# A change to a kernel

A Trainium2 kernel in raw Bass. Each change is traced through the code before it is run; then its result is given, and at the end why.

## The inputs

From the reference program:

~~~python
D_MODEL = 1024
BATCH = 1
SEQ = 256
DEPTH = 1
DEC_BATCH = 1
DEC_SEQ = 32
PAST_LEN = 256
CHUNK = 64
Q_BLOCK = 128
ATT_WIDTH = D_MODEL // 2
HEAD_DIM = 64
N_HEADS = ATT_WIDTH // HEAD_DIM
IDX_HEADS = 8
IDX_DIM = 64
TOPK_MAX = 256
POOL_WIDTH = D_MODEL - ATT_WIDTH
POOL_WINDOWS = (2, 4, 8, 16)
POOL_GROUPS = 4
POOL_GROUP_WIDTH = POOL_WIDTH // POOL_GROUPS
POOL_PAST = 15
N_EXPERTS = 32
TOP_K = 4
D_FF = D_MODEL
SWIGLU_LIMIT = 7.0
SWIGLU_ALPHA = 1.702
LN_EPS = 1e-5
DEEPNORM_ALPHA = (2 * DEPTH) ** 0.25
DEEPNORM_BETA = (8 * DEPTH) ** -0.25
Q_OFF = 0
K_OFF = Q_OFF + N_HEADS * HEAD_DIM
V_OFF = K_OFF + HEAD_DIM
QI_OFF = V_OFF + HEAD_DIM
KI_OFF = QI_OFF + IDX_HEADS * IDX_DIM
WI_OFF = KI_OFF + IDX_DIM
U_OFF = WI_OFF + IDX_HEADS
IN_COLS = U_OFF + POOL_WIDTH
kernel_name = "hymba_dsa_pool_moe_deepnorm_stream"
_drawn_inputs = setup_inputs
def setup_inputs(seed: int = 0) -> dict:
    key = jax.random.key(seed)
    ks = jax.random.split(key, 24)
    f32 = jnp.float32
    nrm = lambda k, shape: jax.random.normal(k, shape, f32)
    w_in = nrm(ks[7], (DEPTH, D_MODEL, IN_COLS)) * D_MODEL ** -0.5
    w_in = w_in.at[:, :, V_OFF:QI_OFF].multiply(DEEPNORM_BETA)
    return {
        'x_prompt': nrm(ks[0], (BATCH, SEQ, D_MODEL)),
        'x_sample': nrm(ks[1], (DEC_BATCH, DEC_SEQ, D_MODEL)),
        'cache_k': nrm(ks[2], (DEPTH, DEC_BATCH, PAST_LEN, HEAD_DIM)),
        'cache_v': nrm(ks[3], (DEPTH, DEC_BATCH, PAST_LEN, HEAD_DIM)),
        'cache_kidx': nrm(ks[4], (DEPTH, DEC_BATCH, PAST_LEN, IDX_DIM)),
        'state_pool': nrm(ks[5], (DEPTH, DEC_BATCH, POOL_PAST, POOL_WIDTH)),
        'ln0_g': 1.0 + 0.02 * nrm(ks[6], (D_MODEL,)),
        'ln0_b': 0.02 * nrm(ks[8], (D_MODEL,)),
        'w_in': w_in,
        'w_o': nrm(ks[9], (DEPTH, D_MODEL, D_MODEL)) * (D_MODEL ** -0.5) * DEEPNORM_BETA,
        'pool_w': nrm(ks[10], (DEPTH, POOL_GROUPS, POOL_GROUP_WIDTH, POOL_GROUP_WIDTH)) * POOL_GROUP_WIDTH ** -0.5,
        'pool_scale': 1.0 + 0.02 * nrm(ks[11], (DEPTH, POOL_WIDTH)),
        'ln1_g': 1.0 + 0.02 * nrm(ks[12], (DEPTH, D_MODEL)),
        'ln1_b': 0.02 * nrm(ks[13], (DEPTH, D_MODEL)),
        'w_router': nrm(ks[14], (DEPTH, D_MODEL, N_EXPERTS)) * D_MODEL ** -0.5,
        'b_router': 0.01 * nrm(ks[15], (DEPTH, N_EXPERTS)),
        'w1': nrm(ks[16], (DEPTH, N_EXPERTS, D_MODEL, 2 * D_FF)) * D_MODEL ** -0.5,
        'b1': 0.01 * nrm(ks[17], (DEPTH, N_EXPERTS, 2 * D_FF)),
        'w2': nrm(ks[18], (DEPTH, N_EXPERTS, D_FF, D_MODEL)) * (D_FF ** -0.5) * DEEPNORM_BETA,
        'b2': 0.01 * nrm(ks[19], (DEPTH, N_EXPERTS, D_MODEL)),
        'ln2_g': 1.0 + 0.02 * nrm(ks[20], (DEPTH, D_MODEL)),
        'ln2_b': 0.02 * nrm(ks[21], (DEPTH, D_MODEL)),
    }
def setup_inputs(seed=0):
    import zlib
    import numpy as np
    out = dict(_drawn_inputs(seed))
    spreads = {}
    factors = {'pool_scale': 3.45,
     'b_router': 3.426,
     'b1': 8.0,
     'b2': 8.0,
     'ln2_g': 2.946,
     'ln2_b': 2.749}
    for name, (base, spread) in spreads.items():
        noise = np.random.default_rng([zlib.crc32(name.encode()), seed]).standard_normal(out[name].shape)
        drawn = base * np.exp(spread * noise) if base else spread * noise
        out[name] = __import__('jax').numpy.asarray(drawn.astype(out[name].dtype))
    for name, factor in factors.items():
        out[name] = (out[name] * factor).astype(out[name].dtype)
    return out
~~~

## The kernel

This version passes the check below. Parts that the changes do not touch are left out, as marked.

~~~python
from contextlib import ExitStack
import concourse.bass as bass
from concourse import mybir
F32 = mybir.dt.float32
F32R = mybir.dt.float32r
BF16 = mybir.dt.bfloat16
I32 = mybir.dt.int32
U32 = mybir.dt.uint32
ALU = mybir.AluOpType
ACT = mybir.ActivationFunctionType
AX = mybir.AxisListType.X
P = 128
CHUNK = 64
HEAD_DIM = 64
N_HEADS = 8
POOL_PAST = 15
WINDOWS = (2, 4, 8, 16)
TOP_K = 4
LIMIT = 7.0
SWIGLU_ALPHA = 1.702
LN_EPS = 1e-5
RESIDUAL = 2.0 ** 0.25
HIDDEN_KEY = -1.0e30
TAKEN = -3.0e38
BLK = 64
def encoder_kernel(nc, ins, outs):
# ... lines 27 to 30 left out
    S, D = x_prompt.shape[1:]
    TS = x_sample.shape[1]
    PAST = cache_k.shape[2]
    NE = w_router.shape[2]
    F = w2.shape[2]
    IN = w_in.shape[2]
    KT = D // P
    TOK = S + TS
    NT = 3
    TOKP = NT * P
    tiles = [(0, P, P), (P, P, 2 * P), (S, TS, PAST + TS)]
    topk = [min(256, S // 4)] * 2 + [min(256, (PAST + TS) // 4)]
    assert (S, TS, D, F, PAST, KT) == (2 * P, 32, 1024, 1024, 2 * P, 8)
    K_OFF = N_HEADS * HEAD_DIM
    QI_OFF = K_OFF + 2 * HEAD_DIM
    KI_OFF = QI_OFF + N_HEADS * HEAD_DIM
    U_OFF = KI_OFF + HEAD_DIM + N_HEADS
    KW = HEAD_DIM + N_HEADS
    LAST_BLK = -(-TOK // BLK)
    SLOT = 2 * 2 * F
    NSLOT = 6
    UW = POOL_PAST + S + POOL_PAST + TS
    U_S = POOL_PAST + S
    with ExitStack() as ctx:
        def sb(name, shape, dt=F32):
            return ctx.enter_context(nc.sbuf_tensor(name, shape, dt))
        def sem(name):
            return ctx.enter_context(nc.semaphore(name))
        ring = sb("ring", [P, NSLOT, SLOT])
        area = sb("area", [P, KT * IN])
        rows = sb("rows", [P, NT, D])
        tokT = sb("tokT", [P, KT, TOK])
        lnb = sb("lnb", [P, 2, D])
# ... lines 64 to 66 left out
        w_router_sb = sb("w_router_sb", [P, KT, NE])
        b_router_sb = sb("b_router_sb", [P, NE])
        pool_scale_sb = sb("pool_scale_sb", [P, 4])
        giveT = sb("giveT", [P, TOKP], F32R)
        y_sb = sb("y_sb", [P, D], F32R)
        ident = sb("ident", [P, P])
        iota_slot = sb("iota_slot", [P, LAST_BLK * BLK])
        iota_exp = sb("iota_exp", [P, NE])
        before = sb("before", [P, P], BF16)
        ones_b = sb("ones_b", [P, P], BF16)
        same_exp = sb("same_exp", [3 * NE, NE + 1])
# ... lines 78 to 83 stand in the diff
        std = sb("std", [P, NT])
        rstd = sb("rstd", [P, NT])
        w_idx = sb("w_idx", [P, NT, N_HEADS])
        max8 = sb("max8", [P, NT, 8])
        row_max = sb("row_max", [P, NT, N_HEADS])
        neg_max = sb("neg_max", [P, NT, N_HEADS])
        row_sum = sb("row_sum", [P, NT, N_HEADS])
        row_inv = sb("row_inv", [P, NT, N_HEADS])
# ... lines 92 to 103 left out
        chosen_b = sb("chosen_b", [P, NT, NE], BF16)
        gate_w = sb("gate_w", [P, NT, NE + 1])
        place = sb("place", [P, NT, NE + 1])
        blocks_f = sb("blocks_f", [1, 3, NE])
        blocks_i = sb("blocks_i", [1, 2, NE], I32)
        w_o_sb = area[:, 0:KT * D].rearrange("p (k n) -> p k n", k=KT)
        out_acc = area[:, KT * D:KT * D + NT * D].rearrange("p (t n) -> p t n", t=NT)
        sums_a = area[:, KT * D:KT * D + 4 * UW].rearrange("p (g n) -> p g n", g=4)
# ... lines 112 to 145 stand in the diff
        pick = carve(area, NT * 2 * BLK).rearrange("p (t h s) -> p t h s", t=NT, h=2)
        g_sb = carve(area, F // 2)
        u_sb = carve(area, F // 2)
        sig_sb = carve(area, F // 2)
        h_sb = carve(area, F // 2)
        hT = carve(area, 4 * P).rearrange("p (c h s) -> p c h s", c=4, h=2)
        x_xT = carve(area, KT * BLK).rearrange("p (k s) -> p k s", k=KT)
        x_pick = carve(area, NT * 2 * BLK).rearrange("p (t h s) -> p t h s", t=NT, h=2)
        x_giveT = carve(area, TOKP)
        x_y = carve(area, D // 2)
        assert used[0] <= KT * D
        ps = ctx.enter_context(nc.psum_tensor("ps", [P, 8, 512], F32))
        ps_gu = ps[:, 0:2, :]
        ps_x = ps[:, 2, :].rearrange("p (k s) -> p k s", k=KT)
        ps_hT = ps[:, 3, :]
        ps_y = ps[:, 4, :]
        ps_c = ps[:, 5:7, :]
        ps_g = ps[:, 7, 0:TOKP + 1]
        x_ps_g = ps[:, 3, 0:TOKP + 1]
        zero_rows = sem("zero_rows")
        ident0 = sem("ident0")
        before0 = sem("before0")
        same0 = sem("same0")
# ... lines 169 to 175 stand in the diff
        small_in = sem("small_in")
        state_in = sem("state_in")
        w_o_in = sem("w_o_in")
        w_in_slot = [sem(f"w_slot{s}") for s in range(NSLOT)]
        bias_in = sem("bias_in")
        bias_left = sem("bias_left")
        bias_ready = sem("bias_ready")
        rows_out = sem("rows_out")
        final_out = sem("final_out")
        dve_step = sem("dve_step")
        var_ready = sem("var_ready")
        std_ready = sem("std_ready")
        ln_done = sem("ln_done")
        tokT_ps = sem("tokT_ps")
        tokT_sb = sem("tokT_sb")
        proj_ps = sem("proj_ps")
# ... lines 192 to 196 left out
        idx_ps = sem("idx_ps")
        idx_relu = sem("idx_relu")
        idx_used = sem("idx_used")
# ... lines 200 to 202 left out
        stateT_ps = sem("stateT_ps")
        stateT_sb = sem("stateT_sb")
        poolmm_ps = sem("poolmm_ps")
# ... lines 206 to 261 left out
        def broadcast_row(ap):
            return ap.rearrange("(a n) -> a n", a=1).partition_broadcast(P) if len(ap.shape) == 1 \
                else ap.partition_broadcast(P)
        w1_v = w1[0].rearrange("e (p k) n -> e p (k n)", k=KT)
        w2_v = w2[0].rearrange("e (h p c) n -> e h p (c n)", h=2, c=4)
        w1_t = ring[:, 0:4, :].rearrange("p s (k n) -> p (s k) n", k=2)
        w2_t = ring[:, 4:6, :].rearrange("p s (c n) -> p s c n", c=4)
        x_views = [x_prompt[0].rearrange("(t p) d -> p t d", p=P), x_sample[0]]
        order = [(KI_OFF, KW)] + [(QI_OFF + P * i, P) for i in range(4)] + [(K_OFF, P)] \
            + [(P * i, P) for i in range(4)] + [(U_OFF + P * i, P) for i in range(4)]
        chunk_of = [0] * 5 + [1] * 5 + [2] * 4
        chunks = [(QI_OFF, U_OFF), (0, QI_OFF), (U_OFF, IN)]
        w_in_sb, at = [], 0
        for a, b in chunks:
            w_in_sb.append(area[:, at:at + KT * (b - a)].rearrange("p (j n) -> p j n", j=KT))
            at += KT * (b - a)
        assert KT * (U_OFF - 0) >= KT * D
        def proj_bank(i):
            return 4 + (i % 4 if i < 10 else i % 2)
        def qk_bank(h):
            return ps[:, h % 3, :]
# ... lines 283 to 293 stand in the diff
                    for part in range(3):
# ... lines 295 to 300 stand in the diff
                                 cache_k[0, 0].rearrange("(c p) d -> p c d", p=P)).then_inc(cache_in, 16)
                    sp.dma_start(cache_rows[:, :, HEAD_DIM:P],
                                 cache_kidx[0, 0].rearrange("(c p) d -> p c d", p=P)).then_inc(cache_in, 16)
                    sp.dma_start(cache_vr[:, :, :],
                                 cache_v[0, 0].rearrange("(c p) d -> p c d", p=P)).then_inc(cache_in, 16)
                    sp.dma_start(state_rows[:, :], state_pool[0, 0]).then_inc(state_in, 16)
            sp.dma_start(pool_w_sb[:, :, :], pool_w[0].rearrange("g c d -> c g d")).then_inc(small_in, 16)
            sp.dma_start(pool_scale_sb[:, :], pool_scale[0].rearrange("(g p) -> p g", p=P),
                         allow_slow_non_contiguous=True).then_inc(small_in, 16)
            sp.dma_start(w_router_sb[:, :, :], w_router[0].rearrange("(p j) n -> p j n", j=KT)).then_inc(small_in, 16)
            sp.dma_start(b_router_sb[:, :], b_router[0].partition_broadcast(P)).then_inc(small_in, 16)
            for s in range(2):
                sp.dma_start(ring[:, s, :], w1_v[0, :, s * SLOT:(s + 1) * SLOT]).then_inc(w_in_slot[s], 16)
# ... lines 314 to 321 stand in the diff
                    sp.dma_start(dram[0, 0, t * P:(t + 1) * P, :],
# ... lines 323 to 338 stand in the diff
            sp.dma_start(lnb[:, 0, :], ln2_g[0].partition_broadcast(P)).then_inc(ln_in[2], 16)
            sp.dma_start(lnb[:, 1, :], ln2_b[0].partition_broadcast(P)).then_inc(ln_in[2], 16)
            with sp.Fori(1, NE) as e:
                for s in range(4):
                    sp.wait_ge(slot_free[s], e)
                    sp.dma_start(ring[:, s, :], w1_v[bass.ds(e, 1), :, s * SLOT:(s + 1) * SLOT]
                                 .rearrange("e p n -> p (e n)")).then_inc(w_in_slot[s], 16)
                for h in range(2):
                    sp.wait_ge(slot_free[4 + h], e)
                    sp.dma_start(ring[:, 4 + h, :], w2_v[bass.ds(e, 1), h]
                                 .rearrange("e p n -> p (e n)")).then_inc(w_in_slot[4 + h], 16)
        @block.gpsimd
        def _(pool):
            nc.gpsimd.memset(rows[:, 2, :], 0.0).then_inc(zero_rows, 1)
            nc.gpsimd.memset(ident[:, :], 0.0).then_inc(ident0, 1)
            pool.wait_ge(ident0, 1)
            nc.gpsimd.affine_select(out=ident[:, :], in_=ident[:, :], compare_op=ALU.not_equal, fill=1.0, base=0,
# ... lines 356 to 358 left out
            nc.gpsimd.affine_select(out=before[:, :], in_=before[:, :], compare_op=ALU.is_ge, fill=1.0, base=0,
# ... lines 360 to 363 left out
            nc.gpsimd.tensor_tensor(same_exp[:, 0:NE], ident[0:3 * NE, 0:NE], ident[0:3 * NE, NE:2 * NE],
                                    ALU.add).then_inc(same0, 1)
            pool.wait_ge(same0, 1)
            nc.gpsimd.tensor_tensor(same_exp[:, 0:NE], same_exp[:, 0:NE], ident[0:3 * NE, 2 * NE:3 * NE],
                                    ALU.add).then_inc(const_ready, 1)
            nc.gpsimd.memset(logits[:, :, :], 0.0).then_inc(const_ready, 1)
            nc.gpsimd.iota(iota_slot[:, :], [[1, LAST_BLK * BLK]], base=0, channel_multiplier=0,
                           allow_small_or_imprecise_dtypes=True).then_inc(const_ready, 1)
            nc.gpsimd.iota(iota_exp[:, :], [[1, NE]], base=0, channel_multiplier=0,
                           allow_small_or_imprecise_dtypes=True).then_inc(const_ready, 1)
            nc.gpsimd.iota(rcount[:, :, :], [[0, 4], [1, 16]], base=1, channel_multiplier=0,
                           allow_small_or_imprecise_dtypes=True).then_inc(const_ready, 1)
            nc.gpsimd.memset(uext[:, :, 0:POOL_PAST], 0.0).then_inc(const_ready, 1)
            pool.wait_ge(proj_sb, len(order))
            pool.wait_ge(stateT_sb, 1)
            pool.wait_ge(proj_ps, len(order))
            src, dst, step = uext, sums_a, 0
            for level in range(4):
                back = 1 << level
                a = 2 * back - 1
                nc.gpsimd.tensor_tensor(dst[:, level:4, a:UW], src[:, level:4, a:UW],
                                        src[:, level:4, a - back:UW - back], ALU.add).then_inc(pool_step, 1)
                step += 1
# ... lines 387 to 402 stand in the diff
                                  rows[0:n, t, j:D:KT], ident[0:n, 0:n])
                        if t < 2 and j % 4 == 3:
                            last.then_inc(ready, 1)
                    if t == 2:
                        last.then_inc(ready, 1)
            def keep_warm(n):
                for _ in range(n):
# ... lines 410 to 423 stand in the diff
                    last = mm(ps[0:w, proj_bank(i), 0:TOK], w_in_sb[chunk][:, j, c0:c0 + w], tokT[:, j, :],
                              start=(j == 0), stop=(j == KT - 1))
                last.then_inc(proj_ps, 1)
            for i in range(6):
                project(i)
            pe.wait_ge(cache_in, 48)
            for c in range(2):
                last = tr(ps[:, 0, c * P:(c + 1) * P], cache_rows[:, c, :], ident[:, :])
            last.then_inc(cacheT_ps, 1)
            pe.wait_ge(proj_sb, 6)
            for t, (t0, n, _) in enumerate(tiles):
                bank, at = (1, t * (P + KW)) if t < 2 else (2, 0)
                tr(ps[0:n, bank, at:at + P], kvT[:, t0:t0 + n], ident[:, :])
                last = tr(ps[0:n, bank, at + P:at + P + KW], kwT[0:KW, t0:t0 + n], ident[0:KW, 0:KW])
# ... lines 438 to 441 left out
            def index_logits(t):
                t0, n, nk = tiles[t]
                k0 = 0 if t < 2 else S
                for pair in range(4):
# ... lines 446 to 452 left out
                    last.then_inc(idx_ps, 1)
# ... lines 454 to 462 left out
            def logits_of(t):
                t0, n, nk = tiles[t]
                k0 = 0 if t < 2 else S
                for h in range(N_HEADS):
                    done = N_HEADS * t + h
                    if h >= 3:
                        pe.wait_ge(qk_used, done - 2)
                    elif h == 0 and t >= 1:
                        pe.wait_ge(qk_used, done)
# ... lines 472 to 505 left out
            def turn_att(t):
                t0, n, _ = tiles[t]
                pe.wait_ge(att_ready, t + 1)
                for k in range(4):
                    last = tr(ps[:, 3, k * n:(k + 1) * n], att_rows[0:n, k * P:(k + 1) * P], ident[0:n, 0:n])
                last.then_inc(attT_ps, 1)
            def mix(t, ks, start, stop):
                t0, n, _ = tiles[t]
                for k in ks:
                    for half in range(2):
                        dst = ps[0:n, 4 * t + half, :] if t < 2 else ps[half * TS:(half + 1) * TS, 2, :]
                        last = mm(dst, tokT[:, k, t0:t0 + n], w_o_sb[:, k, half * 512:(half + 1) * 512],
# ... lines 518 to 520 left out
            logits_of(0)
            project(10)
            project(11)
            attend(0)
            logits_of(1)
            project(12)
            project(13)
            pe.wait_ge(state_in, 16)
# ... lines 529 to 535 stand in the diff
            logits_of(2)
            turn_att(1)
            pe.wait_ge(proj_sb, len(order))
            pe.wait_ge(stateT_sb, 1)
            for part, at in ((0, U_S - POOL_PAST), (1, UW - POOL_PAST)):
                for g in range(4):
                    last = tr(ps[0:POOL_PAST, 4 + part, g * P:(g + 1) * P], uext[:, g, at:at + POOL_PAST],
                              ident[:, :])
            last.then_inc(lastu_ps, 1)
            att_ks, pool_ks = (0, 1, 2, 3), (4, 5, 6, 7)
            pe.wait_ge(w_o_in, 16)
# ... lines 547 to 552 left out
            for g in range(4):
                if g >= 2:
                    pe.wait_ge(poolT_sb, g - 1)
                mm(ps[:, 4 + g % 2, 0:TOK], pool_w_sb[:, g, :], diffT[:, g, :],
                   start=True, stop=True).then_inc(poolmm_ps, 1)
# ... lines 558 to 563 left out
            def rows_to_ps(t, banks):
                _, n, _ = tiles[t]
                pe.wait_ge(ln_done, NT + t + 1)
                for j in range(KT):
                    dst = ps[:, banks[j // 4], (j % 4) * P:(j % 4) * P + n] if t < 2 \
# ... lines 569 to 574 left out
            def route(t, copies):
                t0, n, _ = tiles[t]
# ... lines 577 to 602 left out
            def gather(one, ready, want, done):
                pe.wait_ge(ready, want)
# ... lines 605 to 608 left out
                last.then_inc(done, 1)
            def up_products(x, e, free):
# ... lines 611 to 615 left out
                for k in range(KT):
                    if k % 2 == 0:
                        pe.wait_ge(w_in_slot[k // 2], 16 * (e + 1))
# ... lines 619 to 630 left out
            def down_products(e, h, free):
# ... lines 632 to 636 left out
                pe.wait_ge(w_in_slot[4 + h], 16 * (e + 1))
# ... lines 638 to 645 left out
            def turn_pick(src, dst, gates_of, done):
# ... lines 647 to 651 left out
                last.then_inc(done, 1)
            def combine(t, done, dst=ps_c):
# ... lines 654 to 656 left out
                last.then_inc(done, 1)
            def x_combine(t, done):
# ... lines 659 to 661 left out
                last.then_inc(done, 1)
# ... lines 663 to 665 left out
            pe.wait_ge(bias_ready, 1)
            pe.wait_ge(blocks_ready, 1)
            with pe.Fori(0, NE) as e:
                more = pe.value_load(blocks_i[0:1, 0, bass.ds(e, 1)], min_val=0, max_val=LAST_BLK - 1)
                with pe.If(more > 0):
                    base = pe.value_load(blocks_i[0:1, 1, bass.ds(e, 1)], min_val=0, max_val=NE * LAST_BLK)
# ... lines 672 to 710 left out
            for t in range(NT):
                combine(t, comb_done[t], dst=(ps_c, ps[:, 0:2, :], ps[:, 2:4, :])[t])
        @block.scalar
        def _(act):
            copy = nc.scalar.copy
            def sqrt_of(base, ts=range(NT)):
                for t in ts:
                    n = tiles[t][1]
                    act.wait_ge(var_ready, base + t + 1)
                    nc.scalar.activation(std[0:n, t:t + 1], veps[0:n, t:t + 1], ACT.Sqrt).then_inc(std_ready, 1)
            def tokT_copies(src, done, banks, parts=range(5)):
                for i in parts:
                    act.wait_ge(src, i + 1)
                    if i < 4:
                        t, q = i // 2, i % 2
                        copy(tokT[:, 4 * q:4 * q + 4, t * P:(t + 1) * P],
                             ps[:, banks[i], :].rearrange("p (j t) -> p j t", j=4)).then_inc(done, 1)
# ... lines 728 to 735 stand in the diff
                act.wait_ge(proj_ps, i + 1)
                if i in (0, 5):
                    lo, raw = (kiT2, kwT) if i == 0 else (kT2, kvT)
                    for half in range(2):
                        r = slice(half * HEAD_DIM, (half + 1) * HEAD_DIM)
                        copy(lo[r, 0:S], bank[0:HEAD_DIM, 0:S])
                        copy(lo[r, S + PAST:S + PAST + TS], bank[0:HEAD_DIM, S:TOK])
                    copy(raw[0:w, :], bank[0:w, 0:TOK]).then_inc(proj_sb, 1)
                elif i < 5:
                    copy(qiT[:, i - 1, :], bank[:, 0:TOK]).then_inc(proj_sb, 1)
                elif i < 10:
                    copy(qT[:, i - 6, :], bank[:, 0:TOK]).then_inc(proj_sb, 1)
                else:
                    g = i - 10
                    copy(uext[:, g, POOL_PAST:U_S], bank[:, 0:S])
                    copy(uext[:, g, U_S + POOL_PAST:UW], bank[:, S:TOK]).then_inc(proj_sb, 1)
# ... lines 752 to 754 left out
            for half in range(2):
                r = slice(half * HEAD_DIM, (half + 1) * HEAD_DIM)
                copy(kT2[r, S:S + PAST], ps[0:HEAD_DIM, 0, 0:PAST])
                last = copy(kiT2[r, S:S + PAST], ps[HEAD_DIM:P, 0, 0:PAST])
# ... lines 759 to 762 left out
            copy(kv_rows[0:TS, 2, :], ps[0:TS, 2, 0:P + KW]).then_inc(kvrow_sb, 1)
            def relu_of(t):
                _, n, nk = tiles[t]
                for pair in range(4):
                    n_pair = 4 * t + pair
                    act.wait_ge(idx_ps, n_pair + 1)
                    if n_pair >= 2:
                        act.wait_ge(idx_used, n_pair - 1)
# ... lines 771 to 781 left out
            def exp_of(t):
                _, n, nk = tiles[t]
# ... lines 784 to 789 left out
            def probsT_copies(t):
                _, n, nk = tiles[t]
# ... lines 792 to 801 left out
            def attT_copy(t):
                t0, n, _ = tiles[t]
# ... lines 804 to 813 left out
            act.wait_ge(stateT_ps, 1)
            copy(uext[:, :, U_S:U_S + POOL_PAST],
                 ps[:, 4, 0:4 * POOL_PAST].rearrange("p (g n) -> p g n", g=4)).then_inc(stateT_sb, 1)
# ... lines 817 to 821 left out
            copy(last_u[:, :, :], ps[0:POOL_PAST, 4:6, :]).then_inc(lastu_sb, 1)
# ... lines 823 to 833 left out
            def gated_high(done):
                for g in range(2):
                    r = slice(g * BLK, (g + 1) * BLK)
                    nc.scalar.activation(y_sb[0:BLK, g * 512:(g + 1) * 512], ps_y[r, :], ACT.Copy,
                                         scale=gcol[r, :]).then_inc(done, 1)
# ... lines 839 to 841 left out
            with act.Fori(0, NE) as e:
                more = act.value_load(blocks_i[0:1, 0, bass.ds(e, 1)], min_val=0, max_val=LAST_BLK - 1)
                with act.If(more > 0):
                    base = act.value_load(blocks_i[0:1, 1, bass.ds(e, 1)], min_val=0, max_val=NE * LAST_BLK)
                    with act.Fori(0, more) as i:
# ... lines 847 to 853 left out
                        nc.scalar.activation(sig_sb, g_sb, ACT.Sigmoid, scale=SWIGLU_ALPHA).then_inc(x_sig_ready, 1)
# ... lines 855 to 858 left out
                        nc.scalar.activation(x_y, ps_y, ACT.Copy, scale=x_gcol[:, :]).then_inc(x_y_ready, 1)
                act.wait_ge(gate_ready, e + 1)
                nc.scalar.activation(sig_sb, g_sb, ACT.Sigmoid, scale=SWIGLU_ALPHA).then_inc(sig_ready, 1)
# ... lines 862 to 872 left out
            sqrt_of(2 * NT)
            for t in range(2):
                act.wait_ge(ln_done, 2 * NT + t + 1)
                act.dma_start(y_prompt[0, t * P:(t + 1) * P, :], out_acc[:, t, :]).then_inc(final_out, 16)
            act.wait_ge(ln_done, 3 * NT)
            act.dma_start(y_sample[0], out_acc[0:TS, 2, :]).then_inc(final_out, 16)
            act.wait_ge(final_out, 48)
        @block.vector
        def _(dve):
            v = nc.vector
            step = [0]
            def link(ins):
                step[0] += 1
                ins.then_inc(dve_step, 1)
                dve.wait_ge(dve_step, step[0])
            def layer_norm(t, n, src, base):
                for q in range(2):
                    ins = v.bn_stats(stats[0:n, t, q, :], src[:, q * 512:(q + 1) * 512])
                link(ins)
                link(v.bn_aggr(moments[0:n, t, :], stats[0:n, t, :, :]))
                v.tensor_scalar(veps[0:n, t:t + 1], moments[0:n, t, 1:2], LN_EPS, None, ALU.add).then_inc(var_ready, 1)
                link(v.scalar_tensor_tensor(src, src, moments[0:n, t, 0:1], lnb[0:n, 0, :], ALU.subtract, ALU.mult))
                dve.wait_ge(std_ready, base + t + 1)
# ... lines 896 to 905 stand in the diff
            link(ins)
            link(v.reciprocal(rcount[:, :, :], rcount[:, :, :]))
            dve.wait_ge(bias_in, 6 * 16)
            for part in (1, 2):
                r = slice(0, (3 - part) * NE)
                link(v.tensor_copy(bias_round[r, :], bias_f[r, :]))
                ins = v.tensor_tensor(bias_f[r, :], bias_f[r, :], bias_round[r, :], ALU.subtract)
# ... lines 913 to 918 stand in the diff
                                      N_HEADS ** -0.5 * HEAD_DIM ** -0.5, None, ALU.mult)
            link(ins)
            def index_scores(t):
                _, n, nk = tiles[t]
                sc = score[0:n, t, 0:nk]
                for pair in range(4):
                    n_pair = 4 * t + pair
                    dve.wait_ge(idx_relu, n_pair + 1)
                    for half in range(2):
                        r, w = relu_sb[0:n, n_pair % 2, half, 0:nk], w_idx[0:n, t, 2 * pair + half:2 * pair + half + 1]
                        if pair == 0 and half == 0:
                            link(v.tensor_scalar(sc, r, w, None, ALU.mult))
                        elif half == 0:
                            link(v.scalar_tensor_tensor(sc, r, w, sc, ALU.mult, ALU.add))
                        else:
                            v.scalar_tensor_tensor(sc, r, w, sc, ALU.mult, ALU.add).then_inc(idx_used, 1)
                            dve.wait_ge(idx_used, n_pair + 1)
                if t < 2:
                    link(v.memset(score[0:CHUNK, t, nk - CHUNK:nk], HIDDEN_KEY))
            def keep_top(t):
                _, n, nk = tiles[t]
                sc = score[0:n, t, 0:nk]
                assert topk[t] % 8 == 0
                for _ in range(topk[t] // 8):
                    link(v.max(max8[0:n, t, :], sc))
                    link(v.match_replace(sc, max8[0:n, t, :], sc, TAKEN))
                link(v.tensor_scalar(sc, sc, TAKEN / 2, HIDDEN_KEY, ALU.is_gt, ALU.mult))
            def mask_logits(t):
                _, n, nk = tiles[t]
# ... lines 948 to 956 left out
                v.tensor_scalar(neg_max[0:n, t, :], row_max[0:n, t, :], -1.0, None, ALU.mult).then_inc(max_ready, 1)
            def normalise(t):
                _, n, _ = tiles[t]
# ... lines 960 to 964 left out
                v.tensor_tensor(att_rows[0:n, :].rearrange("p (h d) -> p h d", h=N_HEADS),
                                ps[0:n, 3, :].rearrange("p (h d) -> p h d", h=N_HEADS),
                                row_inv[0:n, t, :].unsqueeze(2).broadcast_to([n, N_HEADS, HEAD_DIM]),
                                ALU.mult).then_inc(att_ready, 1)
# ... lines 969 to 981 left out
            for g, w in enumerate(WINDOWS):
# ... lines 983 to 989 left out
                ins = v.scalar_tensor_tensor(diffT[:, g, S:TOK], s[:, g, U_S + POOL_PAST:UW], 1.0 / w,
                                             uext[:, g, U_S + POOL_PAST:UW], ALU.mult, ALU.subtract)
            ins.then_inc(pool_diff, 1)
            for g in range(4):
                dve.wait_ge(poolmm_ps, g + 1)
                v.tensor_scalar(tokT[:, 4 + g, :], ps[:, 4 + g % 2, 0:TOK], pool_scale_sb[:, g:g + 1], None,
                                ALU.mult).then_inc(poolT_sb, 1)
            def ln1(t):
                _, n, _ = tiles[t]
# ... lines 999 to 1003 left out
                else:
                    for half in range(2):
                        r = rows[0:TS, 2, half * 512:(half + 1) * 512]
                        ins = v.scalar_tensor_tensor(r, r, RESIDUAL, ps[half * TS:(half + 1) * TS, 2, :],
# ... lines 1008 to 1010 left out
            dve.wait_ge(ln_in[1], 32)
# ... lines 1012 to 1016 left out
            for t, (_, n, _) in enumerate(tiles):
                ins = v.tensor_tensor(logits[0:n, t, :], ps[0:n, 0, t * NE:(t + 1) * NE], b_router_sb[0:n, :], ALU.add)
            link(ins)
            for t in range(NT):
                ins = v.max(top8[:, t, :], logits[:, t, :])
# ... lines 1022 to 1024 left out
            for t in range(NT):
                ins = v.max_index(top_i[:, t, :], top8[:, t, :], logits[:, t, :])
            link(ins)
            link(v.tensor_copy(top_f[:, :, :], top_i[:, :, 0:TOP_K]))
            for t in range(NT):
                ins = v.tensor_tensor(onehot[:, t], iota_exp[:, :].unsqueeze(1).broadcast_to([P, TOP_K, NE]),
                                      top_f[:, t, :].unsqueeze(2).broadcast_to([P, TOP_K, NE]), ALU.is_equal)
            link(ins)
            for t in range(NT):
                ins = v.tensor_reduce(chosen[:, t, :], onehot[:, t].rearrange("p k e -> p e k"), AX, ALU.add)
# ... lines 1035 to 1043 left out
            for t in range(NT):
                ins = v.tensor_tensor(weighed[:, t], onehot[:, t],
                                      top_w[:, t, :].unsqueeze(2).broadcast_to([P, TOP_K, NE]), ALU.mult)
            link(ins)
            for t in range(NT):
                ins = v.tensor_reduce(gate_w[:, t, 0:NE], weighed[:, t].rearrange("p k e -> p e k"), AX, ALU.add)
# ... lines 1050 to 1071 left out
            for t, (_, n, _) in enumerate(tiles):
                v.tensor_scalar(out_acc[0:n, t, :], rows[0:n, t, :], RESIDUAL, None, ALU.mult).then_inc(acc_init, 1)
            dve.wait_ge(acc_init, NT)
            v.tensor_scalar(giveT[:, :], rows[:, 0, 0:TOKP], 0.0, None, ALU.mult).then_inc(giveT_ready, 1)
            v.tensor_scalar(y_sb[:, :], rows[:, 0, :], 0.0, None, ALU.mult).then_inc(y_ready, 1)
            def select(e):
                v.tensor_copy(sel[:, :], same_exp[:, e].broadcast_to([3 * NE, BLK])).then_inc(sel_ready, 1)
            def gated_low(e):
                for g in range(2):
                    r = slice(g * BLK, (g + 1) * BLK)
                    dve.wait_ge(y_high, 2 * e + 1 + g)
                    ins = v.scalar_tensor_tensor(y_sb[BLK:P, g * 512:(g + 1) * 512], ps_y[r, :], gcol[r, :],
                                                 y_sb[0:BLK, g * 512:(g + 1) * 512].bitcast(F32),
                                                 ALU.mult, ALU.subtract)
                ins.then_inc(y_ready, 1)
            select(slice(0, 1))
            def swiglu(gu, gate, sig, up, prod, want, h_out):
# ... lines 1089 to 1093 left out
                v.scalar_tensor_tensor(u_sb, u_sb, 1.0, g_sb, ALU.add, ALU.mult).then_inc(prod, 1)
                dve.wait_ge(prod, want)
                dve.wait_ge(sig, want)
                v.tensor_tensor(h_sb, u_sb, sig_sb, ALU.mult).then_inc(h_out, 1)
            def accumulate(t, comb, want, done, src=ps_c):
                _, n, _ = tiles[t]
                dve.wait_ge(comb, want)
                acc = out_acc[0:n, t, :].rearrange("p (h n) -> p h n", h=2)
                v.tensor_tensor(acc, acc, src[0:n, :, :], ALU.add).then_inc(done, 1)
            dve.wait_ge(blocks_ready, 1)
            with dve.Fori(0, NE) as e:
                more = dve.value_load(blocks_i[0:1, 0, bass.ds(e, 1)], min_val=0, max_val=LAST_BLK - 1)
                with dve.If(more > 0):
                    base = dve.value_load(blocks_i[0:1, 1, bass.ds(e, 1)], min_val=0, max_val=NE * LAST_BLK)
# ... lines 1108 to 1125 left out
            dve.wait_ge(ln_in[2], 32)
# ... lines 1127 to 1133 left out
def kernel(**inputs):
# ... lines 1135 to 1139 left out
    arrays, ins, outs = {}, [], []
    for name in _INS:
        a = _np.ascontiguousarray(inputs[name])
        arrays[f"in_{name}_dram"] = a
        ins.append(nc.dram_tensor(f"in_{name}_dram", a.shape, _mybir.dt.from_np(a.dtype), kind="ExternalInput").ap())
    for i, shape in enumerate(_OUTS):
        outs.append(nc.dram_tensor(f"out_{i}_dram", shape, _mybir.dt.float32, kind="ExternalOutput").ap())
# ... lines 1147 to 1149 left out
~~~

## The check

Each version is built for the chip and then run in the instruction-level simulator with its race detector on. The run must end, and the outputs must be finite and agree with the reference within bounds. A version can fail by a data race, a semaphore race, a deadlock, NaN or inf, wrong values, a read of memory that it has not written, or a refusal by the build. The simulator fills memory that was never written with NaN and refuses most reads of bytes that still belong to an earlier tile.

## Change 1, to the kernel above

~~~diff
--- before.py
+++ after.py
@@ -78,6 +78,8 @@
         sel = sb("sel", [3 * NE, BLK], BF16)
         gcol = sb("gcol", [P, 1])
         x_gcol = sb("x_gcol", [P, 1])
+        ln0T = sb("ln0T", [P, 2, KT])
+        shift = sb("shift", [P, NT])
         stats = sb("stats", [P, NT, 2, 6])
         moments = sb("moments", [P, NT, 2])
         veps = sb("veps", [P, NT])
@@ -112,34 +114,35 @@
         sums_b = area[:, KT * D + 4 * UW:KT * D + 8 * UW].rearrange("p (g n) -> p g n", g=4)
         BP = KT * D + NT * D
         bias_parts = area[0:3 * NE, BP:BP + 3 * F // 2].bitcast(BF16)
-        assert BP + 3 * F // 2 <= KT * IN
-        spare = ring[:, 2:6, :].rearrange("p s n -> p (s n)")
+        last_u = area[0:POOL_PAST, BP + 3 * F // 2:BP + 3 * F // 2 + D].rearrange("p (s c) -> p s c", s=2)
+        assert BP + 3 * F // 2 + D <= KT * IN
         used = [0]
         def carve(base, n):
             at = used[0]
             used[0] += n
             return base[:, at:at + n]
-        qT = carve(spare, 4 * TOK).rearrange("p (i t) -> p i t", i=4)
+        spare = ring[:, 2:6, :].rearrange("p s n -> p (s n)")
         qiT = carve(spare, 4 * TOK).rearrange("p (i t) -> p i t", i=4)
-        kT2 = carve(spare, S + PAST + TS)
         kiT2 = carve(spare, S + PAST + TS)
         kvT = carve(spare, TOK)
         kwT = carve(spare, TOK)
         relu_sb = carve(spare, 4 * 288).rearrange("p (b h n) -> p b h n", b=2, h=2)
+        cache_rows = carve(spare, 2 * P).rearrange("p (c d) -> p c d", c=2)
+        assert used[0] <= SLOT
+        used[0] = SLOT
+        bias_f = carve(spare, 3 * F)[0:3 * NE, :]
+        state_rows = carve(spare, 4 * P)[0:POOL_PAST, :]
+        pool_w_sb = carve(spare, 4 * P).rearrange("p (g c) -> p g c", g=4)
+        assert used[0] == 2 * SLOT
+        qT = carve(spare, 4 * TOK).rearrange("p (i t) -> p i t", i=4)
+        kT2 = carve(spare, S + PAST + TS)
         probsT = carve(spare, 2 * 8 * P)
+        bias_round = probsT.bitcast(BF16)[0:2 * NE, 0:3 * F]
         att_rows = carve(spare, N_HEADS * HEAD_DIM)
-        cache_rows = carve(spare, 2 * P).rearrange("p (c d) -> p c d", c=2)
         cache_vr = carve(spare, 2 * HEAD_DIM).rearrange("p (c d) -> p c d", c=2)
         diffT = carve(spare, 4 * TOK).rearrange("p (g t) -> p g t", g=4)
-        pool_w_sb = carve(spare, 4 * P).rearrange("p (g c) -> p g c", g=4)
-        narrow = carve(spare, D)
-        last_u = narrow[32:32 + POOL_PAST, :].rearrange("p (s c) -> p s c", s=2)
-        state_rows = narrow[64:64 + POOL_PAST, 0:4 * P]
-        ident_state = slice(64, 64 + POOL_PAST)
         rcount = carve(spare, 4 * 16).rearrange("p (g n) -> p g n", g=4)
-        bias_round = probsT.bitcast(BF16)[0:2 * NE, 0:3 * F]
         probs = carve(spare, 8 * 288)
-        bias_f = carve(spare, 3 * F)[0:3 * NE, :]
         assert used[0] <= 4 * SLOT
         used[0] = 0
         xT = carve(area, KT * BLK).rearrange("p (k s) -> p k s", k=KT)
@@ -169,7 +172,11 @@
         ident_ready = sem("ident_ready")
         const_ready = sem("const_ready")
         pool_step = sem("pool_step")
-        x_in = [sem(f"x_in{t}") for t in range(2)]
+        x_in = [sem(f"x_in{t}") for t in range(NT)]
+        ln0T_in = sem("ln0T_in")
+        norm_ready = sem("norm_ready")
+        normed = sem("normed")
+        tokT_sb_v = sem("tokT_sb_v")
         ln_in = [sem(f"ln_in{i}") for i in range(3)]
         w_in_in = [sem(f"w_in_in{i}") for i in range(3)]
         cache_in = sem("cache_in")
@@ -283,11 +290,12 @@
         block = ctx.enter_context(nc.Block())
         @block.sync
         def _(sp):
-            sp.dma_start(rows[:, 0:2, :], x_views[0]).then_inc(x_in[0], 16)
+            for t in range(2):
+                sp.dma_start(rows[:, t, :], x_views[0][:, t, :]).then_inc(x_in[t], 16)
             sp.wait_ge(zero_rows, 1)
-            sp.dma_start(rows[0:TS, 2, :], x_views[1]).then_inc(x_in[1], 16)
-            sp.dma_start(lnb[:, 0, :], ln0_g.partition_broadcast(P)).then_inc(ln_in[0], 16)
-            sp.dma_start(lnb[:, 1, :], ln0_b.partition_broadcast(P)).then_inc(ln_in[0], 16)
+            sp.dma_start(rows[0:TS, 2, :], x_views[1]).then_inc(x_in[2], 16)
+            sp.dma_start(ln0T[:, 0, :], ln0_g.rearrange("(p j) -> p j", j=KT)).then_inc(ln0T_in, 16)
+            sp.dma_start(ln0T[:, 1, :], ln0_b.rearrange("(p j) -> p j", j=KT)).then_inc(ln0T_in, 16)
             w_in_v = w_in[0].rearrange("(p j) n -> p j n", j=KT)
             for i, (a, b) in enumerate(chunks):
                 if i == 1:
@@ -295,6 +303,9 @@
                         r = slice(part * NE, (part + 1) * NE)
                         sp.dma_start(bias_f[r, 0:2 * F], b1[0]).then_inc(bias_in, 16)
                         sp.dma_start(bias_f[r, 2 * F:3 * F], b2[0]).then_inc(bias_in, 16)
+                elif i == 2:
+                    sp.dma_start(lnb[:, 0, :], ln0_g.partition_broadcast(P)).then_inc(ln_in[0], 16)
+                    sp.dma_start(lnb[:, 1, :], ln0_b.partition_broadcast(P)).then_inc(ln_in[0], 16)
                 sp.dma_start(w_in_sb[i], w_in_v[:, :, a:b]).then_inc(w_in_in[i], 16)
                 if i == 0:
                     sp.dma_start(cache_rows[:, :, 0:HEAD_DIM],
@@ -314,8 +325,6 @@
             sp.wait_ge(ln_done, NT)
             sp.dma_start(lnb[:, 0, :], ln1_g[0].partition_broadcast(P)).then_inc(ln_in[1], 16)
             sp.dma_start(lnb[:, 1, :], ln1_b[0].partition_broadcast(P)).then_inc(ln_in[1], 16)
-            sp.wait_ge(proj_ps, 10)
-            sp.dma_start(w_o_sb, w_o[0].rearrange("(k p) n -> p k n", p=P)).then_inc(w_o_in, 16)
             sp.wait_ge(kvrow_sb, 2)
             for t in range(2):
                 for off, dram in ((0, k_prompt), (HEAD_DIM, v_prompt), (P, kidx_prompt)):
@@ -323,16 +332,21 @@
                                  kv_rows[:, t, off:off + HEAD_DIM]).then_inc(rows_out, 16)
             for off, dram in ((0, k_sample), (HEAD_DIM, v_sample), (P, kidx_sample)):
                 sp.dma_start(dram[0, 0], kv_rows[0:TS, 2, off:off + HEAD_DIM]).then_inc(rows_out, 16)
+            sp.wait_ge(proj_ps, 10)
+            sp.dma_start(w_o_sb, w_o[0].rearrange("(k p) n -> p k n", p=P)).then_inc(w_o_in, 16)
+            sp.wait_ge(idx_ps, 4 * NT)
+            sp.wait_ge(idx_used, 4 * NT)
+            sp.dma_start(ring[:, 2, :], w1_v[0, :, 2 * SLOT:3 * SLOT]).then_inc(w_in_slot[2], 16)
             sp.wait_ge(lastu_sb, 1)
             sp.dma_start(pool_prompt[0, 0], last_u[:, 0, :]).then_inc(rows_out, 16)
             sp.dma_start(pool_sample[0, 0], last_u[:, 1, :]).then_inc(rows_out, 16)
+            sp.wait_ge(bias_ready, 1)
+            sp.wait_ge(stateT_ps, 1)
+            sp.wait_ge(poolmm_ps, 4)
+            sp.dma_start(ring[:, 3, :], w1_v[0, :, 3 * SLOT:4 * SLOT]).then_inc(w_in_slot[3], 16)
             sp.wait_ge(attT_ps, NT)
             sp.wait_ge(att_ready, NT)
-            sp.wait_ge(poolmm_ps, 4)
             sp.wait_ge(rows_out, 16 * 11)
-            sp.wait_ge(bias_ready, 1)
-            for s in range(2, 4):
-                sp.dma_start(ring[:, s, :], w1_v[0, :, s * SLOT:(s + 1) * SLOT]).then_inc(w_in_slot[s], 16)
             for h in range(2):
                 sp.dma_start(ring[:, 4 + h, :], w2_v[0, h]).then_inc(w_in_slot[4 + h], 16)
             sp.wait_ge(ln_done, 2 * NT)
@@ -387,16 +401,17 @@
                 pool.wait_ge(pool_step, step)
                 src, dst = dst, (sums_b if dst is sums_a else sums_a)
             pool.wait_ge(bias_left, 1)
+            pool.wait_ge(proj_ps, len(order))
             nc.gpsimd.tensor_copy(bias_parts, bias_f).then_inc(bias_ready, 1)
         @block.tensor
         def _(pe):
             mm = nc.tensor.matmul
             tr = nc.tensor.transpose
-            def rows_to_tokT(done, ready):
+            def rows_to_tokT(ready):
                 for t, (t0, n, _) in enumerate(tiles):
                     if t >= 1:
                         keep_warm(8)
-                    pe.wait_ge(done, t + 1)
+                    pe.wait_ge(normed, t + 1)
                     for j in range(KT):
                         last = tr(ps[:, t * 2 + j // 4 if t < 2 else 4, (j % 4) * P:(j % 4) * P + n] if t < 2 else
                                   ps[:, 4, j * TS:(j + 1) * TS],
@@ -410,14 +425,15 @@
                     mm(ps[:, 7, 0:P], ident[:, :], ident[:, :], start=True, stop=True)
             pe.wait_ge(ident_ready, 1)
             keep_warm(24)
-            rows_to_tokT(ln_done, tokT_ps)
+            rows_to_tokT(tokT_ps)
             def project(i):
                 c0, w = order[i]
                 chunk = chunk_of[i]
                 c0 -= chunks[chunk][0]
                 pe.wait_ge(w_in_in[chunk], 16)
                 if i == 0:
-                    pe.wait_ge(tokT_sb, 5)
+                    pe.wait_ge(tokT_sb, 2)
+                    pe.wait_ge(tokT_sb_v, 3)
                 if i >= 4:
                     pe.wait_ge(proj_sb, max(k for k in range(i) if proj_bank(k) == proj_bank(i)) + 1)
                 for j in range(KT):
@@ -529,7 +545,7 @@
             pe.wait_ge(proj_sb, 13)
             for g in range(4):
                 last = tr(ps[:, 4, g * POOL_PAST:(g + 1) * POOL_PAST], state_rows[:, g * P:(g + 1) * P],
-                          ident[ident_state, ident_state])
+                          ident[0:POOL_PAST, 0:POOL_PAST])
             last.then_inc(stateT_ps, 1)
             turn_att(0)
             attend(1)
@@ -728,8 +744,19 @@
                     else:
                         copy(tokT[:, :, S:TOK],
                              ps[:, banks[i], 0:KT * TS].rearrange("p (j t) -> p j t", j=KT)).then_inc(done, 1)
-            sqrt_of(0)
-            tokT_copies(tokT_ps, tokT_sb, range(5))
+            for t, (_, n, _) in enumerate(tiles):
+                sqrt_of(0, (t,))
+                act.wait_ge(norm_ready, t + 1)
+                nc.scalar.activation(rows[0:n, t, :], rows[0:n, t, :], ACT.Identity, scale=rstd[0:n, t:t + 1],
+                                     bias=shift[0:n, t:t + 1]).then_inc(normed, 1)
+            act.wait_ge(ln0T_in, 32)
+            for i in range(2):
+                act.wait_ge(tokT_ps, i + 1)
+                for j in range(4):
+                    g, b = (ln0T[:, w, 4 * i + j:4 * i + j + 1] for w in range(2))
+                    last = nc.scalar.activation(tokT[:, 4 * i + j, 0:P], ps[:, i, j * P:(j + 1) * P], ACT.Identity,
+                                                scale=g, bias=b)
+                last.then_inc(tokT_sb, 1)
             def take(i):
                 c0, w = order[i]
                 bank = ps[:, proj_bank(i), :]
@@ -896,10 +923,32 @@
                 link(v.reciprocal(rstd[0:n, t:t + 1], std[0:n, t:t + 1]))
                 v.scalar_tensor_tensor(src, src, rstd[0:n, t:t + 1], lnb[0:n, 1, :], ALU.mult, ALU.add)\
                     .then_inc(ln_done, 1)
-            dve.wait_ge(ln_in[0], 32)
+            def variance(t, n, src):
+                for q in range(2):
+                    ins = v.bn_stats(stats[0:n, t, q, :], src[:, q * 512:(q + 1) * 512])
+                link(ins)
+                link(v.bn_aggr(moments[0:n, t, :], stats[0:n, t, :, :]))
+                v.tensor_scalar(veps[0:n, t:t + 1], moments[0:n, t, 1:2], LN_EPS, None, ALU.add).then_inc(var_ready, 1)
+            def factors(t, n, base):
+                dve.wait_ge(std_ready, base + t + 1)
+                link(v.reciprocal(rstd[0:n, t:t + 1], std[0:n, t:t + 1]))
+                v.scalar_tensor_tensor(shift[0:n, t:t + 1], moments[0:n, t, 0:1], -1.0, rstd[0:n, t:t + 1],
+                                       ALU.mult, ALU.mult).then_inc(norm_ready, 1)
             for t, (_, n, _) in enumerate(tiles):
-                dve.wait_ge(x_in[t // 2], 16)
-                layer_norm(t, n, rows[0:n, t, :], 0)
+                dve.wait_ge(x_in[t], 16)
+                variance(t, n, rows[0:n, t, :])
+                if t >= 1:
+                    factors(t - 1, tiles[t - 1][1], 0)
+            factors(2, TS, 0)
+            dve.wait_ge(ln0T_in, 32)
+            for i in (2, 3, 4):
+                dve.wait_ge(tokT_ps, i + 1)
+                js = range(4 * (i - 2), 4 * (i - 2) + 4) if i < 4 else range(KT)
+                for j in js:
+                    src, dst = (ps[:, i, (j % 4) * P:(j % 4 + 1) * P], tokT[:, j, P:2 * P]) if i < 4 \
+                        else (ps[:, 4, j * TS:(j + 1) * TS], tokT[:, j, S:TOK])
+                    ins = v.tensor_scalar(dst, src, ln0T[:, 0, j:j + 1], ln0T[:, 1, j:j + 1], ALU.mult, ALU.add)
+                ins.then_inc(tokT_sb_v, 1)
             dve.wait_ge(const_ready, 8)
             for g, w in enumerate(WINDOWS):
                 ins = v.tensor_scalar(rcount[:, g, :], rcount[:, g, :], float(w), None, ALU.min)
@@ -913,6 +962,13 @@
                 if part == 1:
                     link(ins)
             ins.then_inc(bias_left, 1)
+            dve.wait_ge(ln_in[0], 32)
+            dve.wait_ge(normed, NT)
+            dve.wait_ge(tokT_ps, 5)
+            for t, (_, n, _) in enumerate(tiles):
+                link(v.tensor_tensor(rows[0:n, t, :], rows[0:n, t, :], lnb[0:n, 0, :], ALU.mult))
+                v.tensor_tensor(rows[0:n, t, :], rows[0:n, t, :], lnb[0:n, 1, :], ALU.add).then_inc(ln_done, 1)
+            dve.wait_ge(ln_done, NT)
             dve.wait_ge(kvrow_sb, 2)
             for t, (_, n, _) in enumerate(tiles):
                 ins = v.tensor_scalar(w_idx[0:n, t, :], kv_rows[0:n, t, P + HEAD_DIM:P + KW],
~~~

### Trace

1. The hunks, in order.
- New tiles `ln0T` [P,2,8] and `shift` [P,3].
- `last_u` moves to `area` partitions 0..14. `spare` is re-carved: slot 2 holds `qiT`, `kiT2`, `kvT`, `kwT`, `relu_sb`, `cache_rows`; slot 3 holds `bias_f`, `state_rows`, `pool_w_sb`; slots 4 and 5 hold the rest.
- Semaphores: three `x_in`, and new `ln0T_in`, `norm_ready`, `normed`, `tokT_sb_v`.
- SP: `x` loaded per tile, `ln0T` loaded, the `lnb` ln0 load moved to `i == 2`.
- SP: the `w_o` load moves later; slots 2 and 3 of `ring` are loaded separately with new waits.
- Pool: one more `wait_ge(proj_ps, len(order))`.
- PE: transposes wait on `normed`; `project(0)` waits on `tokT_sb` 2 and `tokT_sb_v` 3.
- PE: the state transpose uses `ident[0:15, 0:15]`.
- ACT: normalises `rows` in place and evacuates banks 0 and 1 with gain and bias.
- DVE: `variance` and `factors`; evacuation of banks 2, 3, 4.
- DVE: applies `lnb` to `rows` later and increments `ln_done` three times.

2. Space. SLOT = 4096, TOK = 288, IN = 1736.
- Slot 2: 1152 + 544 + 288 + 288 + 1152 + 256 = 3680 ≤ 4096.
- Slot 3: 4096 + 3072 + 512 + 512 = 8192 = 2·SLOT, as the assert demands.
- Slots 4 and 5: 1152 + 544 + 2048 + 512 + 128 + 1152 + 64 + 2304 = 7904, ending at 16096 ≤ 16384.
- `last_u`: BP = 11264, so it spans 12800..13824 ≤ 13888.
- The new tiles add 64 + 12 bytes per partition.
All asserts hold.

3. Does `last_u` overwrite something live? Chunk 2 of `w_in` lies at 9792..13888, which covers 12800..13824. Its readers are `project(10..13)`. The PE transposes that feed `last_u` follow `pe.wait_ge(proj_sb, len(order))`, which implies `proj_ps` = 14. The ACT wait before `copy(last_u...)` is left out. `sums_b` ends at 8192 + 8·318 = 10736, `out_acc` at 11264 and `bias_parts` at 12800, so none overlaps. Both operands of the copy now start at partition 0.

4. The normalisation chain by hand.
- DVE: `variance(0)` gives `var_ready` 1 and `variance(1)` gives 2. `factors(0)` waits `std_ready` 1 and gives `norm_ready` 1.
- `variance(2)` gives 3, then `factors(1)` and `factors(2)` give `norm_ready` 2 and 3.
- ACT: sqrt of tile 0, wait `norm_ready` 1, write `rows[:,0]`, `normed` 1; likewise for tiles 1 and 2.
A cycle? `factors(1)` needs sqrt 1, which needs `var_ready` 2 and ACT past `norm_ready` 1; both come earlier on DVE. `factors(2)` resolves the same way. ACT's write of `rows[t]` follows the `bn_stats` reads through `link` and `norm_ready`. `shift` = (mean · −1) · rstd, so `x·rstd + shift` is the normalised row. `shift` and `rstd` are written on `0:n` before ACT reads `0:n`.

5. Gain layout. The transpose takes `rows[0:n, t, j:D:KT]`, so partition p of block j is feature 8p + j. `ln0T` uses `"(p j) -> p j"`, the same feature, with a contiguous last dimension of 32 bytes. Bank 0 holds j = 0..3 of tile 0 and bank 1 holds j = 4..7, matching `4 * i + j`. For i = 2, `js` = 0..3; for i = 3, 4..7; for i = 4, bank 4 at `j * TS`. Both pointer scalars are fp32 in SBUF, with one PSUM tensor input. Both engines wait `ln0T_in` 32, the full count.

6. PSUM banks. PE increments `tokT_ps` to 1, 2 (banks 0, 1), 3, 4 (banks 2, 3) and 5 (bank 4); `keep_warm` uses bank 7. ACT reads 0 and 1, DVE reads 2 to 4, so no bank is shared. `project(0)` writes bank 4 after `tokT_sb_v` 3, whose third increment sits on the last bank 4 read. Later writes to banks 0 to 2 follow the same two waits.

7. `tokT_sb` now reaches 2 instead of 5. The printed wait was changed with it. `tokT_copies` keeps a `done` parameter, and its later calls and the waits in `route` are left out. `var_ready`, `std_ready` and `ln_done` still reach 3 in this phase.

8. The late update of `rows`. DVE waits `normed` 3 for ACT's writes, `tokT_ps` 5 for PE's reads and `ln_in[0]` 32. The multiply is linked to the add, and `dve.wait_ge(ln_done, NT)` covers later DVE reads. SP overwrites `lnb` only after `sp.wait_ge(ln_done, NT)`. A cycle through SP? Every load DVE needs (`bias_in`, `ln_in[0]`) is issued before that wait, and DVE does not wait on `kvrow_sb` until afterwards.

9. The slot 2 load, behind `idx_ps` 12 and `idx_used` 12.
- `qiT`, `kiT2` are read by `index_logits`; `idx_ps` sits on the last matmul, and the Trainium skill (TensorE: Matmul & The Clock Gate) states that matmuls complete in program order.
- `kvT`, `kwT`, `cache_rows` are read by earlier PE transposes, also covered by `kvrow_sb` 2 for the first two.
- `relu_sb` is read by DVE; pairs 0..11 give `idx_used` 1..12, each waited on, and each `half == 0` read is linked.
- ACT writes of these tiles precede their readers.
The output stores read `kv_rows` and `last_u`; `kv_rows` is not carved from `spare`. Lines 446–452 and 771–781 are left out.

10. The slot 3 load. `bias_f`: DVE's accesses lead to `bias_left`, then Pool's copy gives `bias_ready` 1. `state_rows`: `stateT_ps` 1 sits on the last of four transposes. `pool_w_sb`: `poolmm_ps` 4. Each of the three has its wait. The state transpose now has both operands at partition 0 over 15 rows, and `state_in` 16 precedes it.

11. Slots 4 and 5. The remaining waits are `attT_ps` 3, `att_ready` 3, `rows_out` 176, with `poolmm_ps` 4 passed earlier on SP. `qT`, `kT2`, `probs`, `probsT`, `cache_vr`, `att_rows` finish through attention; `diffT` and `rcount` through `poolmm_ps`; `bias_round` through `bias_ready`. `bias_round` still aliases `probsT` with DVE's use unmoved, and 3072 bf16 fit in 4096. `rows_out` counts 6 + 3 + 2 = 11 stores, 176.

12. SP order. The sequence is `ln_done` 3, `kvrow_sb` 2, `proj_ps` 10, index counts, `lastu_sb`. Does any producer need a later DMA? `w_o_in` is waited on by PE after `lastu_ps`, and the `w_o` load needs only `proj_ps` 10. It covers 0..8192, within chunks 0 and 1 (0..9792), read by `project(0..9)`. `poolmm_ps` follows `w_o_in` on PE, already issued. The extra Pool wait repeats one already passed.

13. Weighing. No printed line leaves an access unordered, the counts agree and the layouts match. The riskiest new access is the early load into `ring[:, 2, :]`, closed by `sp.wait_ge(idx_ps, 4 * NT)` and `sp.wait_ge(idx_used, 4 * NT)`. Next are the unprinted later calls of `tokT_copies` and the unprinted users of the slot 2 tiles. The forecast is that the version passes; a data race on slot 2 or 3 is the likeliest alternative.

Verdict before the run: it passes the check (chance of passing: 77 in 100).

### Result

The version passed the check.

## Why change 1 passed

A near version failed with a semaphore race:

~~~text
SemaphoreRace: The program ends on core 0 but no engine of the core is ordered after these semaphore increments. Wait for each on core 0 before the program ends (a plain Pool drain also waits for Pool's own DMAs):
  semaphore $128 rows_out: SP (I-95) (incremented it to 160), SP (I-96) (incremented it to 176)
~~~

From that version to this one (the hunks that bear on the fault; 10 others are left out):

~~~diff
--- before.py
+++ after.py
@@ -337,4 +347,5 @@
             sp.wait_ge(attT_ps, NT)
             sp.wait_ge(att_ready, NT)
+            sp.wait_ge(rows_out, 16 * 11)
             for h in range(2):
                 sp.dma_start(ring[:, 4 + h, :], w2_v[0, h]).then_inc(w_in_slot[4 + h], 16)
~~~

The change holds because each load into a reused slot of `ring` waits for the printed users of the tiles carved there. Slot 2 waits on `idx_ps` and `idx_used` at 12. Slot 3 waits on `bias_ready` 1, `stateT_ps` 1 and `poolmm_ps` 4.

The easiest place to break it was the rewrite of the SP waits. `last_u` moves from `spare` into `area`, so `sp.wait_ge(rows_out, 16 * 11)` no longer guards those bytes against the `w2` loads and looks removable. The change keeps it.

In the printed hunk the near version has the same SP lines without that wait; its ten other hunks are left out. Its message states the deciding rule: before the program ends, some engine of the core must be ordered after the semaphore increments of its DMA stores. SP issues 6 + 3 + 2 = 11 stores on `rows_out`, and the count reaches 176. The two named increments, I-95 to 160 and I-96 to 176, are likely the tenth and eleventh, the `pool_prompt` and `pool_sample` stores from `last_u`. The kept line is the only printed wait on `rows_out`; `act.wait_ge(final_out, 48)` counts the three `y` stores alone.

The Trainium skill (DMA: Bandwidth & Descriptors) states that only the full completion increment shows that a DMA's data has landed, and that placing two DMAs on one queue is no substitute for waiting on that increment. What a chip does with those stores unwaited at the end is not run.

The trace in hindsight. Step 11 held the deciding line: it listed the `rows_out` wait and counted 6 + 3 + 2 = 11 stores, 176. It filed that wait as a guard of slots 4 and 5 and missed its role at the program's end, which the near version's message shows. Steps 9 and 10 closed the slot 2 and slot 3 loads. 

Steps 3, 7, 9 and 11 rested on left-out lines: the ACT wait before `copy(last_u...)`, the later calls of `tokT_copies`, the bodies of `index_logits` and `relu_of`, and the attention readers. The pass settles those doubts for the simulator's check; the chip is not run.

To carry over. When a buffer moves and the waits of a DMA queue are regrouped, check each wait for a second role before dropping it: some engine must still be ordered after every output store's semaphore increment before the program ends.
